# A change to a kernel

A Trainium2 kernel in raw Bass. Each change is traced through the code before it is run; then its result is given, and at the end why.

## The inputs

From the reference program:

~~~python
D_MODEL = 1024
BATCH = 1
SEQ = 256
DEPTH = 1
CHUNK = 64
N_META = 16
HEAD_DIM = 64
Q_BLOCK = 128
POOL_WINDOWS = (2, 4, 8, 16)
N_POOL_GROUPS = 4
POOL_WIDTH = D_MODEL // 4
POOL_GROUP = POOL_WIDTH // N_POOL_GROUPS
FOX_HEADS = (3 * D_MODEL // 8) // HEAD_DIM
FOX_WIDTH = FOX_HEADS * HEAD_DIM
SB_HEADS = (3 * D_MODEL // 8) // HEAD_DIM
SB_WIDTH = SB_HEADS * HEAD_DIM
MIX_WIDTH = POOL_WIDTH + FOX_WIDTH + SB_WIDTH
IN_WIDTH = POOL_WIDTH + 3 * FOX_WIDTH + FOX_HEADS + 3 * SB_WIDTH
IN_SPLITS = (
    POOL_WIDTH,
    POOL_WIDTH + FOX_WIDTH,
    POOL_WIDTH + 2 * FOX_WIDTH,
    POOL_WIDTH + 3 * FOX_WIDTH,
    POOL_WIDTH + 3 * FOX_WIDTH + FOX_HEADS,
    POOL_WIDTH + 3 * FOX_WIDTH + FOX_HEADS + SB_WIDTH,
    POOL_WIDTH + 3 * FOX_WIDTH + FOX_HEADS + 2 * SB_WIDTH,
)
D_FF = ((8 * D_MODEL // 3 + 255) // 256) * 256
EPS = 1e-6
DEPTH_2 = 2
D_FF_2 = 4 * D_MODEL
CONV_CH = D_MODEL // 2
CONV_WIDTH = 31
ATTN_HEAD_DIM = 64
MOBA_BLOCK = 256
def setup_inputs(seed=0):
    out = dict(first_inputs(seed))
    for name, value in second_inputs(seed + 1).items():
        if name != "x":
            out[name + "_2"] = value
    return out
def setup_inputs(seed=0):
    import zlib
    import numpy as np
    out = dict(_drawn_inputs(seed))
    spreads = {}
    factors = {'mix_norm_2': 2.914,
     'ab_ln_g_2': 13.902,
     'ab_ln_b_2': 29.233,
     'c_conv_b_2': 22.279,
     'c_b_r_2': 64.0,
     'c_b_i_2': 28.981,
     'mlp_norm_2': 5.035}
    for name, (base, spread) in spreads.items():
        noise = np.random.default_rng([zlib.crc32(name.encode()), seed]).standard_normal(out[name].shape)
        drawn = base * np.exp(spread * noise) if base else spread * noise
        out[name] = __import__('jax').numpy.asarray(drawn.astype(out[name].dtype))
    for name, factor in factors.items():
        out[name] = (out[name] * factor).astype(out[name].dtype)
    return out
~~~

## The kernel

This version passes the check below. Parts that the changes do not touch are left out, as marked.

~~~python
from contextlib import ExitStack
import concourse.bass as bass
from concourse import mybir
F32 = mybir.dt.float32
F32R = mybir.dt.float32r
ALU = mybir.AluOpType
ACT = mybir.ActivationFunctionType
AX = mybir.AxisListType.X
P = 128
DM = 1024
KC = DM // P
SEQ = 256
NMETA = 16
T1 = NMETA + SEQ
# ... lines 15 to 22 left out
CONV_T = 31
CONV_C = 4
SHIFTS = 4
CONV_Q = 8
CONV_X = SEQ + SHIFTS * (CONV_Q - 1)
LRU_T = 4
# ... lines 29 to 31 left out
R = 4
LOOKAHEAD = R - 1
FINAL_D = 5
FINAL_PAIRS = 3
WARM_UP = 16
PIECES = KC // 2
IN1 = 0
OUT1 = IN1 + 21
MLP1 = OUT1 + KC
IN2 = MLP1 + 3 * FF1
MLP2 = IN2 + 20 + KC
IN3 = MLP2 + 2 * FF2
OUT3 = IN3 + 16
MLP3 = OUT3 + KC
NSLABS = MLP3 + 2 * FF2
EARLY = tuple(n + i for n in (IN1, MLP1, IN2, MLP2, IN3, MLP3) for i in range(2)) + (IN2 - 1, IN3 - 1)
QF, KF, VF, PU, QS, KS, VS = 0, 3, 6, 9, 11, 14, 17
def in1_scale(d):
    return QSCALE if QF <= d < KF or QS <= d < KS else 1.0
def in1_lo(d):
    return NMETA if QF < d < KF or QS <= d < KS else 0
IN1_ORDER = (QF, KF, VF, QF + 1, KF + 1, VF + 1, QF + 2, KF + 2, VF + 2, PU, PU + 1, QS, KS, KS + 1, VS, QS + 1, KS + 2,
             VS + 1, VS + 2, QS + 2)
FOX_READY = 7
ROW1_SLOT = 14
SB_SCORES, SB_SUMS, SB_VALUES = {8: 0, 11: 1, 14: 2}, {10: 0, 13: 1, 16: 2}, {13: 0, 15: 1, 18: 2}
SB_LN, SB_SP, SB_HI, SB_W = SB_SCORES, {9: 0, 12: 1, 15: 2}, {9: 0, 12: 1, 15: 2}, {11: 0, 14: 1, 17: 2}
FOX_COPY, FOX_STAT, FOX_NORM = {7: 0, 11: 1, 15: 2}, {8: 0, 12: 1, 16: 2}, {10: 0, 13: 1, 17: 2}
# ... lines 60 to 65 stand in the diff
CONV_CHUNK = 3
CAT2_STEP = {12: 0, 13: 1, 15: 2, 16: 3, 17: 4}
OUT2_STEP = {13: 0, 14: 1, 16: 2, 17: 3, 18: 4}
OUT2_ORDER = (4, 5, 6, 0, 1, 2, 3, 7)
LN_MEAN_STEP, LN_VAR_STEP = 9, 10
IN3_ORDER = tuple(range(8, 16)) + tuple(range(8))
E_IN1 = 0
E_MLP1 = E_IN1 + 21
E_IN2 = E_MLP1 + 2 * FF1
E_MLP2 = E_IN2 + 20
E_IN3 = E_MLP2 + FF2
E_MLP3 = E_IN3 + 16
(ACC_OUT1, ACC_MLP1, ACC_OUT2, ACC_MLP2, ACC_OUT3, ACC_MLP3) = range(6)
(A_NORM1, A_MIX1, A_NORM2, A_MIX0, A_CAT2, A_MLP0, A_MIXC, A_LRU, A_MLPC) = range(9)
(F_MIX1, F_CAT2, F_CONV, F_LRU) = range(4)
(N_NORM1, N_NORM2, N_MIX0, N_MLP0, N_MIXC, N_MLPC, N_FINAL) = range(7)
RS0 = (0, 1, 2, 4, 5, 6, 7)
# ... lines 83 to 89 stand in the diff
GAIN = {N_NORM1: COL["norm1"], N_NORM2: COL["norm2"], N_MIX0: G_PROD, N_MLP0: COL["mlp_norm_2"],
        N_MIXC: COL["mix_norm_2"] + KC, N_MLPC: COL["mlp_norm_2"] + KC, N_FINAL: COL["final_norm_2"]}
SBQ = (0, 112, 240)
SBC = (0, 256, 400)
SBN = (256, 144, 16)
SBW = 416
FOX_S, MOBA_S = FOX_HEADS, MOBA_HEADS
FOX_U, MOBA_U = 2 * FOX_S, 2 * MOBA_S
FL_P = HD + FOX_HEADS
FOX_N = (NMETA + P, NMETA + SEQ)
FOX_TILES = ((P, NMETA), (P, P, NMETA))
MOBA_N = (P, 2 * P)
MOBA_TILES = ((P,), (P, P))
def build(nc, slabs, xT, par_in, fbias_in, poolw_in, gatew_in, convw_in, out):
    with ExitStack() as ctx:
        def sb(name, shape, dt=F32):
            return ctx.enter_context(nc.sbuf_tensor(name, shape, dt))
        def sem(name):
            return ctx.enter_context(nc.semaphore(name))
        bank = [ctx.enter_context(nc.psum_tensor(f"bank{i}", [P, 512], F32)) for i in range(8)]
        gemm_bank = bank[0:2]
        acc_bank = bank[2:6]
        stat_bank = bank[6]
        aux_bank = bank[7]
        def half(b, j):
            return b[:, SEQ * (j % 2):SEQ * (j % 2) + SEQ]
        def slot_bank(u):
            return acc_bank[3] if u % 2 else gemm_bank[0]
# ... lines 118 to 125 left out
        af = sb("af", [P, KC, SEQ])
# ... lines 127 to 133 left out
        r1 = sb("r1", [P, SEQ])
        proj = sb("proj", [P, 20, T1])
        hidhi = sb("hidhi", [P, 4, SEQ], F32R)
        hidlo = sb("hidlo", [P, 4, SEQ], F32R)
        tri_r = sb("tri_r", [P, P], F32R)
        ones_r = sb("ones_r", [P, P], F32R)
        par = sb("par", [P, PAR_N + KC])
# ... lines 141 to 147 left out
        dist = sb("dist", [P, 2, SEQ])
# ... lines 149 to 156 left out
        hidg = ssb[:, :, 0:SEQ]
        hidu = prob[:, 0:2, 0:SEQ]
        probT = sb("probT", [P, 2, 3 * P])
        y = sb("y", [P, KC, SEQ])
        hid, hid2 = y[:, 0:2, :], y[:, 2:4, :]
        zpad = sb("zpad", [P, CONV_C, CONV_X + SHIFTS])
        t8 = sb("t8", [P, KC, SEQ])
        cv = t8[:, 0:CONV_C, :]
        n_convw, n_zsh = CONV_C * 4 * CONV_Q * 32, CONV_C * 4 * CONV_X
        shared = sb("shared", [P, n_convw + n_zsh])
        convw = shared[:, 0:n_convw].rearrange("p (k g q m) -> p k g q m", k=CONV_C, g=4, q=CONV_Q)
        zsh = shared[:, n_convw:n_convw + n_zsh].rearrange("p (k g x) -> p k g x", k=CONV_C, g=4)
# ... lines 169 to 182 left out
        pd = first_only(P, 2, SEQ)
        sbz = [first_only(P, 2, SBW) for _ in range(2)]
        sbt, sbs = first_only(P, 2, SBW), first_only(P, 2, SBW)
        sbhi, sblo = (t[:, :, :].rearrange("p a b -> p (a b)")[:, 0:2 * SBW].rearrange("p (a b) -> p a b", a=2)
                      for t in (hidhi, hidlo))
        lam = sb("lam", [P, 4, KC])
        raw_loaded = [sem(f"raw_loaded{s}") for s in range(R)]
        piece_loaded = [[sem(f"piece_loaded{b}_{i}") for i in range(PIECES)] for b in range(2)]
        piece_hi, piece_lo = sem("piece_hi"), sem("piece_lo")
        hi_done, lo_done, slab_used = sem("hi_done"), sem("lo_done"), sem("slab_used")
        gemm_evac, acc_ready, prod_ready = sem("gemm_evac"), sem("acc_ready"), sem("prod_ready")
        x_loaded = [sem(f"x_loaded{i}") for i in range(KC // 2)]
        par_loaded, small_loaded = sem("par_loaded"), sem("small_loaded")
        consts, gprod = sem("consts"), sem("gprod")
        h_ready, h_final = sem("h_ready"), sem("h_final")
        sq_ready, sum_ready, stat_ready, rstd_ready = sem("sq_ready"), sem("sum_ready"), sem("stat_ready"), sem("rstd_ready")
        var2_ready = sem("var2_ready")
        af_ready, ahi_ready, alo_ready = sem("af_ready"), sem("ahi_ready"), sem("alo_ready")
        act_hid, hid_hi, hid_lo = sem("act_hid"), sem("hid_hi"), sem("hid_lo")
        fl_x, fl_ln, cum_ready, cum_t = sem("fl_x"), sem("fl_ln"), sem("cum_ready"), sem("cum_t")
        vT, v_ready = sem("vT"), sem("v_ready")
        s_ready, s_biased, m_ready, p_ready = sem("s_ready"), sem("s_biased"), sem("m_ready"), sem("p_ready")
        p_normed, pT, pT_copied, o_ready = sem("p_normed"), sem("pT"), sem("pT_copied"), sem("o_ready")
        o_copied = sem("o_copied")
        fox_T, fox_T_copied = sem("fox_T"), sem("fox_T_copied")
        z_ready, z_masked, z_ln, l_ready, r_ready = (sem("z_ready"), sem("z_masked"), sem("z_ln"), sem("l_ready"),
                                                     sem("r_ready"))
        sb_ones, sb_hi, sb_lo, sb_sq = sem("sb_ones"), sem("sb_hi"), sem("sb_lo"), sem("sb_sq")
        sb_stat, sb_std = sem("sb_stat"), sem("sb_std")
        r_masked, w_ready, sbo_ready, sbo_copied = sem("r_masked"), sem("w_ready"), sem("sbo_ready"), sem("sbo_copied")
        pool_d, pool_mixed = sem("pool_d"), sem("pool_mixed")
# ... lines 214 to 220 stand in the diff
        lam_ln, lam_ready, tap0 = sem("lam_ln"), sem("lam_ready"), sem("tap0")
        lru_sum, lru_gate, lru_exp, lru_aa, lru_m2 = sem("lru_sum"), sem("lru_gate"), sem("lru_exp"), sem("lru_aa"), sem("lru_m2")
        lru_root, lru_gelu, lru_ix, pad0 = sem("lru_root"), sem("lru_gelu"), sem("lru_ix"), sem("pad0")
        dve_chain, act_chain, pool_chain = sem("dve_chain"), sem("act_chain"), sem("pool_chain")
        scaled, fin_ready, stored = sem("scaled"), sem("fin_ready"), sem("stored")
        gatew = vtok[:, :, :].rearrange("p a b -> p (a b)")[:, 0:2 * DM].rearrange("p (g c t) -> p g c t", g=2, c=KC)
        flat = proj[:, :, :].rearrange("p c t -> p (c t)")
        sb_bank = (aux_bank, gemm_bank[1])
        sbo_bank = (half(gemm_bank[0], 0), half(gemm_bank[0], 1), half(aux_bank, 0))
        sbs_bank = (half(gemm_bank[0], 0), half(gemm_bank[0], 1), half(aux_bank, 1))
        consts_done = 13
        def hid_buf(f, last):
            return 2 if f == last else f % 2
        def row_operand(s, k):
            if s == A_LRU and k < 2:
                return hidhi[:, k, :], hidlo[:, k, :]
            return ahi[:, k, NMETA:], alo[:, k, NMETA:]
        block = ctx.enter_context(nc.Block())
        @block.sync
        def _(sp):
            sp.dma_start(h[:, 0:2, :], xT[:, 0:2, :]).then_inc(x_loaded[0], 16)
            for i in range(PIECES):
                for b in range(2):
                    sp.dma_start(raw[:, b, 2 * i:2 * i + 2, :], slabs[b][:, 2 * i:2 * i + 2, :]).then_inc(piece_loaded[b][i], 16)
            for s in range(2, R):
                sp.dma_start(raw[:, s, :, :], slabs[s]).then_inc(raw_loaded[s], 16)
            with sp.Fori(1, NSLABS // R) as it:
                for s in range(R):
# ... lines 249 to 258 left out
        def _(pool):
# ... lines 260 to 267 left out
            def pair_sums(i, lo=NMETA, n=KC // 2):
                for j in range(n):
                    pool.wait_ge(sq_ready, KC * i + 2 * j + 2)
                    a, b = sq[:, 2 * j, lo:], sq[:, 2 * j + 1, lo:]
                    pool.tensor_tensor(t8[:, j, :] if i == N_MIX0 else a, a, b, ALU.add).then_inc(sum_ready, 1)
# ... lines 273 to 282 left out
            step(pool.memset(block64[:, :], 0.0))
            step(pool.memset(block64[0:HD, 0:HD], 1.0))
            step(pool.memset(block64[HD:P, HD:P], 1.0))
            pool.memset(zero6[:, :], 0.0).then_inc(consts, 1)
            step(pool.memset(tri[:, :], 1.0))
            select(tri[:, :], ALU.is_ge, 0.0, 0, [[-1, P]], 1)
            step(pool.memset(fmask[:, :, :], 0.0))
            select(fmask[:, :, :], ALU.is_ge, -BIG, NMETA, [[P, 2], [-1, T1]], 1)
            step(pool.memset(sbneg[:, :], 0.0))
            for i in range(3):
                select(sbneg[:, SBC[i]:SBC[i] + SBN[i]], ALU.is_gt, -BIG, NMETA + SBQ[i] - P * i, [[1, SBN[i]]], -1)
            step(pool.iota(dist[:, :, :], pattern=[[P, 2], [-1, SEQ]], base=0, channel_multiplier=1,
                           allow_small_or_imprecise_dtypes=True))
            select(dist[:, :, :], ALU.is_ge, BIG, 0, [[P, 2], [-1, SEQ]], 1)
            step(pool.memset(zpad[:, :, CONV_T - 1 + SEQ:], 0.0))
            pool.memset(zpad[:, :, 0:CONV_T - 1], 0.0).then_inc(consts, 1)
            pool.wait_ge(gemm_evac, E_IN1 + 2 + IN1_ORDER.index(PU + 1))
            u_ = proj[:, PU:PU + 2, :]
            step(pool.tensor_tensor(win[:, :, 1:], u_[:, :, 1:], u_[:, :, 0:T1 - 1], ALU.add))
            step(pool.tensor_tensor(win2[:, :, 3:], win[:, :, 3:], win[:, :, 1:T1 - 2], ALU.add))
            step(pool.tensor_tensor(win[:, 1, 7:], win2[:, 1, 7:], win2[:, 1, 3:T1 - 4], ALU.add))
            pool.tensor_tensor(win2[:, 1, 15:], win[:, 1, 15:], win[:, 1, 7:T1 - 8], ALU.add).then_inc(pool_d, 1)
            pair_sums(N_NORM2)
            for k in range(CONV_C):
                pool.dma_start(convw[:, k, :, :, :], convw_in[:, k, :, :, :]).then_inc(convw_loaded, 16)
            pair_sums(N_MIX0)
            for i in range(CONV_C):
                k = GLU_ORDER[i]
# ... lines 311 to 316 stand in the diff
                        pool.dma_start(zsh[32 * s:32 * s + 32, k, g, :], zpad[32 * g:32 * g + 32, k, s:s + CONV_X])\
                            .then_inc(z_shifted[i], 16)
            pool.wait_ge(o_ready, FOX_S + MOBA_S)
            for g in range(2):
                pool.dma_start(gatew[:, g, :, :], gatew_in[g]).then_inc(gatew_loaded, 16)
            pair_sums(N_MLP0)
            pair_sums(N_MIXC)
            for j in range(KC):
                pool.wait_ge(lru_gate, 2 * j + 2)
                pool.tensor_tensor(y[:, j, :], y[:, j, :], af[:, j, :], ALU.mult).then_inc(lru_ix, 1)
            for j in range(KC):
                pool.wait_ge(lru_exp, j + 1)
                pool.tensor_tensor(sq[:, j, NMETA:], proj[:, 8 + j, NMETA:], proj[:, 8 + j, NMETA:], ALU.mult).then_inc(lru_aa, 1)
            pair_sums(N_MLPC)
            pair_sums(N_FINAL, n=FINAL_PAIRS)
        @block.scalar
        def _(act):
            chain = [0]
            def link(ins):
                chain[0] += 1
                ins.then_inc(act_chain, 1)
                act.wait_ge(act_chain, chain[0])
            act.dma_start(par[:, 0:PAR_N], par_in).then_inc(par_loaded, 16)
            for c in range(2, KC, 2):
                act.dma_start(h[:, c:c + 2, :], xT[:, c:c + 2, :]).then_inc(x_loaded[c // 2], 16)
            act.dma_start(fbias[:, :], fbias_in).then_inc(small_loaded, 16)
            act.dma_start(poolw[:, :, :], poolw_in).then_inc(small_loaded, 16)
            def split(n, q=0):
# ... lines 345 to 356 left out
            def residual_hi(i, lo=NMETA):
                for k in range(KC):
                    act.wait_ge(h_ready, KC * (i - 1) + k + 1)
                    if i < N_FINAL:
                        g = GAIN[i] + k
                        act.activation(ahi[:, k, lo:], h[:, k, lo:], ACT.Copy, scale=par[:, g:g + 1]).then_inc(ahi_ready, 1)
# ... lines 363 to 369 left out
            def inverse_root(dst, tmp, src, n, least=eps):
                link(act.activation(tmp, src, ACT.Ln, bias=least[:, 0:1], scale=1.0 / n))
# ... lines 372 to 382 left out
            def probabilities(s, s0, keys):
                for hd in range(2):
# ... lines 385 to 388 left out
                    elif s >= 2:
# ... lines 390 to 411 left out
            for i in range(PIECES):
                act.wait_ge(x_loaded[i], 16)
                for k in (2 * i, 2 * i + 1):
                    g = GAIN[N_NORM1] + k
                    act.activation(ahi[:, k, :], h[:, k, :], ACT.Copy, scale=par[:, g:g + 1]).then_inc(ahi_ready, 1)
# ... lines 417 to 425 left out
            for n in range(IN1, IN1 + FOX_READY + 1):
                split_ahead(n)
                if n == IN1 + 2:
                    act.wait_ge(fl_x, 1)
                    link(act.activation(lf[:, 1, :], lf[:, 0, :], ACT.Abs))
                    link(act.activation(lf[:, 2, :], lf[:, 1, :], ACT.Exp, scale=-1.0))
# ... lines 432 to 437 left out
            for u in range(ROW1_SLOT + KC):
# ... lines 439 to 443 left out
                elif u >= ROW1_SLOT:
# ... lines 445 to 486 left out
                if u in SB_LN:
# ... lines 488 to 491 left out
                    link(act.activation(sbt, sbz[p % 2], ACT.Abs))
                    link(act.activation(sbt, sbt, ACT.Exp, scale=-1.0))
# ... lines 494 to 499 left out
            norm_factor(N_NORM2, stat_bank[:, 0:SEQ])
# ... lines 501 to 524 left out
            inverse_root(rstd[:, NMETA:], std[:, NMETA:], std[:, NMETA:], DM, eps2).then_inc(rstd_ready, 1)
            act.wait_ge(rstd_ready, RS0[N_MIX0] + 1)
            inverse_root(r1[:, :], std[:, NMETA:], half(stat_bank, 0), DM).then_inc(rstd_ready, 1)
            for i in range(len(IN2_FIRST)):
                split_ahead(IN2 + i)
                if i in (1, 3, 5, 7):
                    k = GLU_ORDER[i // 2]
                    act.wait_ge(gemm_evac, E_IN2 + i + 1)
                    act.activation(sq[:, k, NMETA:], proj[:, 4 + k, NMETA:], ACT.Sigmoid).then_inc(glu, 1)
            exp_ln_tables()
            n = IN2 + len(IN2_FIRST)
            for u in range(MOBA_U + 3):
                if u in IN2_STEP or u in OUT2_STEP:
                    split_ahead(n)
                    n += 1
                if u == max(IN2_STEP) + 1:
                    act.wait_ge(slab_used, OUT2)
                    operand_hi(A_CAT2, F_CAT2, CAT2_STEP[u])
                if u % 2 == 0:
                    if 1 <= u // 2 <= MOBA_S:
                        transposed(u // 2 - 1, FOX_S, moba_copies)
                    if u % 4 == 0 and u < MOBA_U:
                        pair = u // 4
                        act.wait_ge(vT, 7 + pair)
                        act.activation(vtok[:, 0:2, P * pair:P * pair + P],
                                       acc_bank[2][:, 0:2 * P].rearrange("p (g d) -> p g d", g=2), ACT.Copy).then_inc(v_ready, 1)
                    if u // 2 < MOBA_S:
                        probabilities(u // 2, FOX_S, MOBA_N)
                if u >= 6 and u % 4 == 2:
# ... lines 554 to 562 stand in the diff
                        act.wait_ge(ln_dev, k + 1)
                        act.activation(sq[:, k, NMETA:], cv[:, k, :], ACT.Square).then_inc(ln_sq, 1)
                if u == LN_VAR_STEP:
                    act.wait_ge(ln_var, 1)
                    inverse_root(r1[:, :], std[:, NMETA:], half(acc_bank[3], 1), CONV_C * P).then_inc(ln_std, 1)
                if u == MOBA_U:
                    for k in range(CONV_C):
                        g, b = COL["ab_ln_g_2"] + k, COL["ab_ln_b_2"] + k
                        act.wait_ge(ln_norm, k + 1)
                        act.activation(af[:, CONV_CHUNK + k, :], cv[:, k, :], ACT.Silu, scale=par[:, g:g + 1], bias=par[:, b:b + 1])\
                            .then_inc(af_ready, 1)
                if u in CAT2_STEP and u > max(IN2_STEP) + 1:
                    operand_hi(A_CAT2, F_CAT2, CAT2_STEP[u])
            for i in range(max(CAT2_STEP.values()) + 1, KC):
                operand_hi(A_CAT2, F_CAT2, i)
                split_ahead(OUT2 + i)
            exp_ln_tables()
            link(act.activation(lam[:, 0, :], par[:, COL["c_lambda_2"]:COL["c_lambda_2"] + KC], ACT.Abs))
            link(act.activation(lam[:, 1, :], lam[:, 0, :], ACT.Exp, scale=-1.0))
            act.activation(lam[:, 2, :], lam[:, 1, :], ACT.Ln, bias=1.0).then_inc(lam_ln, 1)
            residual_hi(N_MLP0)
            squares()
            split_early(MLP2)
            norm_factor(N_MLP0, stat_bank[:, 0:SEQ])
            def squared_relu(f, n, e0, q=0, row=True):
                split_ahead(n, q)
                act.wait_ge(gemm_evac, e0 + f + 1 + 2 * q)
                if f == 2:
# ... lines 591 to 609 left out
            norm_factor(N_MIXC, stat_bank[:, 0:SEQ])
            def gates(k):
                act.wait_ge(lru_sum, k + 1)
                for g, (dst, name) in enumerate(((sq[:, k, NMETA:], "c_b_r_2"), (y[:, k, :], "c_b_i_2"))):
                    b = COL[name] + k
                    act.activation(dst, half(acc_bank[k % 4], g), ACT.Sigmoid, bias=par[:, b:b + 1]).then_inc(lru_gate, 1)
# ... lines 616 to 622 left out
            for i in range(2 * KC):
                if IN3 + i < OUT3 - 1:
                    split_ahead(IN3 + i)
                if i < KC:
                    w, b = COL["c_conv_w_2"] + KC * (LRU_T - 1) + i, COL["c_conv_b_2"] + i
                    act.wait_ge(gemm_evac, E_IN3 + i + 1)
                    act.activation(af[:, i, :], proj[:, 8 + i, NMETA:], ACT.Identity, scale=par[:, w:w + 1],
                                   bias=par[:, b:b + 1]).then_inc(tap0, 1)
# ... lines 631 to 655 left out
            norm_factor(N_MLPC, stat_bank[:, 0:SEQ])
            squared_relu_mlp(MLP3, E_MLP3)
            residual_hi(N_FINAL)
            for k in range(FINAL_D, KC):
                g = GAIN[N_FINAL] + k
                act.activation(af[:, k, :], h[:, k, NMETA:], ACT.Copy, scale=par[:, g:g + 1]).then_inc(scaled, 1)
            norm_factor(N_FINAL, stat_bank[:, 0:SEQ])
        @block.vector
        def _(dve):
            chain = [0]
            def link(ins):
                chain[0] += 1
                ins.then_inc(dve_chain, 1)
                dve.wait_ge(dve_chain, chain[0])
# ... lines 670 to 685 left out
            def residual_lo(i, s, k, lo=NMETA):
                g = GAIN[i] + k
                dve.wait_ge(ahi_ready, KC * s + k + 1)
                dve.scalar_tensor_tensor(alo[:, k, lo:], h[:, k, lo:], par[:, g:g + 1], ahi[:, k, lo:].bitcast(F32),
                                         ALU.mult, ALU.subtract).then_inc(alo_ready, 1)
            def acc_add(m, n, i, s):
                for j in range(KC):
# ... lines 693 to 696 left out
                    dve.tensor_tensor(h[:, j, NMETA:], half(acc_bank[j // 2], j), h[:, j, NMETA:], ALU.add)\
# ... lines 698 to 701 left out
            def take(n, src, d, scale=1.0, lo=NMETA, ahead=True):
                dve.wait_ge(slab_used, n + 1)
                dve.scalar_tensor_tensor(proj[:, d, lo:], src[:, lo:T1], scale, rstd[:, lo:],
                                         ALU.mult, ALU.mult).then_inc(gemm_evac, 1)
# ... lines 706 to 718 left out
            def normalized(s, s0, keys):
                n, u = keys[s % 2], 2 * s
                dve.wait_ge(p_ready, 2 * (s0 + s) + 2)
                link(dve.reciprocal(rinv[:, u:u + 2], rsum[:, u:u + 2]))
                for hd in range(2):
                    pr = prob[:, 2 * (s % 2) + hd, 0:n]
                    dve.tensor_scalar(pr, pr, rinv[:, u + hd:u + hd + 1], None, ALU.mult).then_inc(p_normed, 1)
# ... lines 726 to 732 left out
            g0, g1 = COL["final_norm"], COL["mix_norm_2"]
            dve.tensor_tensor(par[:, G_PROD:G_PROD + KC], par[:, g0:g0 + KC], par[:, g1:g1 + KC], ALU.mult).then_inc(gprod, 1)
            link(dve.tensor_tensor(gg[:, :], par[:, g0:g0 + KC], par[:, g0:g0 + KC], ALU.mult))
# ... lines 736 to 751 left out
            dve.tensor_tensor(lf[:, 4, :], gemm_bank[0][0:FL_P, 0:T1], rstd[0:FL_P, :], ALU.mult).then_inc(gemm_evac, 1)
            dve.wait_ge(gemm_evac, E_IN1 + 1)
            dve.tensor_scalar(lf[:, 0, :], lf[:, 4, :], fbias[:, 0:1], None, ALU.add).then_inc(fl_x, 1)
            split_ahead(IN1)
            for n in range(IN1 + 1, IN1 + FOX_READY + 1):
                d = IN1_ORDER[n - IN1 - 1]
                take(n, in1_bank(n - IN1), d, in1_scale(d), in1_lo(d))
                if n == IN1 + 5:
                    dve.wait_ge(fl_ln, 1)
                    link(dve.scalar_tensor_tensor(lf[:, 1, :], lf[:, 0, :], 0.0, lf[:, 3, :], ALU.min, ALU.subtract))
                    dve.wait_ge(consts, consts_done)
                    dve.tensor_tensor_scan(cum[:, :], lf[:, 1, :], zero6[:, :], 0.0, ALU.add, ALU.add).then_inc(cum_ready, 1)
                if n in (IN1 + 6, IN1 + 7):
                    for k in range(4 * (n - IN1 - 6), 4 * (n - IN1 - 5)):
                        dve.tensor_scalar(gmat[:, k, :], ones[:, :], gg[:, k:k + 1], None, ALU.mult).then_inc(gprod, 1)
            def fox_bias(s, hd, dst):
                t, n = s % 2, FOX_N[s % 2]
                c = FOX_HEADS * t + 2 * (s // 2) + hd
                return dve.scalar_tensor_tensor(dst, acc_bank[hd][:, 0:n], cumT[:, c:c + 1], fmask[:, t, 0:n],
                                                ALU.add, ALU.add)
            dve.wait_ge(cum_t, 1)
            dve.tensor_scalar(cumT[:, :], aux_bank[:, 0:2 * FOX_HEADS], 1.0, None, ALU.mult).then_inc(cum_t, 1)
            dve.wait_ge(cum_t, 2)
            def head_norm(k):
                g = COL["fox_out_gain"] + k
                dve.scalar_tensor_tensor(af[:, 2 + k, :], y[:, 2 + k, :], par[:, g:g + 1], sq[:, k, NMETA:],
                                         ALU.mult, ALU.mult).then_inc(af_ready, 1)
            for u in range(ROW1_SLOT + KC):
# ... lines 780 to 789 left out
                if u in SB_SCORES:
# ... lines 791 to 794 left out
                    for hd in range(2):
                        ins = dve.tensor_tensor(sbz[p % 2][:, hd, :], sb_bank[hd][:, 0:SBW], sbneg[:, :], ALU.add)
                    ins.then_inc(z_masked, 1)
                if u in SB_SP:
# ... lines 799 to 802 left out
                    dve.scalar_tensor_tensor(sbs, sbz[p % 2], 0.0, sbt, ALU.max, ALU.add).then_inc(l_ready, 1)
# ... lines 804 to 809 left out
                if u == 7:
                    dve.wait_ge(pool_mixed, 1)
                    for c in range(2):
                        g = COL["pool_scale"] + c
                        dve.tensor_scalar(af[:, c, :], half(aux_bank, c), par[:, g:g + 1], None, ALU.mult).then_inc(af_ready, 1)
# ... lines 815 to 823 left out
                if u == 6:
                    dve.wait_ge(pool_d, 1)
                    for w, buf, p0, c in ((2, win, 0, 0), (4, win2, HD, 0), (8, win, 0, 1), (16, win2, HD, 1)):
                        ins = dve.scalar_tensor_tensor(pd[p0:p0 + HD, c, :], buf[p0:p0 + HD, c, NMETA:], 1.0 / w,
                                                       proj[p0:p0 + HD, PU + c, NMETA:], ALU.mult, ALU.subtract)
# ... lines 829 to 837 left out
            def swiglu(f, n, q=0, row=True):
                dve.wait_ge(slab_used, n + 1 + 12 * q)
                src = aux_bank if f == 1 else gemm_bank[0]
                dve.tensor_tensor(hidg[:, f % 2, :], src[:, NMETA:T1], rstd[:, NMETA:], ALU.mult).then_inc(gemm_evac, 1)
                split_ahead(n, 3 * q)
                dve.wait_ge(slab_used, n + 2 + 12 * q)
                dve.tensor_tensor(hidu[:, f % 2, :], gemm_bank[1][:, NMETA:T1], rstd[:, NMETA:], ALU.mult).then_inc(gemm_evac, 1)
                dve.wait_ge(gemm_evac, E_MLP1 + 2 * f + 2 + 8 * q)
                dve.wait_ge(act_hid, f + 1 + 4 * q)
                dve.tensor_tensor(hid2[:, f % 2, :], hidu[:, f % 2, :], hid[:, f % 2, :], ALU.mult).then_inc(prod_ready, 1)
                dve.wait_ge(hid_hi, f + 1 + 4 * q)
                b = hid_buf(f, FF1 - 1)
                dve.tensor_tensor(hidlo[:, b, :], hid2[:, f % 2, :], hidhi[:, b, :].bitcast(F32),
                                  ALU.subtract).then_inc(hid_lo, 1)
                split_ahead(n + 1, 3 * q)
                if f >= 1 and row:
                    split_ahead(n + 2, 3 * q)
            swiglu(0, MLP1)
            swiglu(1, MLP1 + 2)
            with dve.Fori(0, (FF1 - 6) // 4) as it:
                for j in range(4):
                    swiglu(2 + j, MLP1 + 5 + 3 * j, it)
            swiglu(FF1 - 4, IN2 - 13)
            swiglu(FF1 - 3, IN2 - 10)
            swiglu(FF1 - 2, IN2 - 7, row=False)
            swiglu(FF1 - 1, IN2 - 5)
            split_ahead(IN2 - 2)
            acc_add(ACC_MLP1, IN2 - 1, N_MIX0, A_MIX0)
            split_early(IN2)
            dve.wait_ge(stat_ready, N_MIX0 + 1)
            link(dve.tensor_scalar(std[:, NMETA:], half(stat_bank, 0), EPS, None, ALU.mult))
            dve.tensor_tensor(std[:, NMETA:], half(stat_bank, 1), std[:, NMETA:], ALU.add).then_inc(var2_ready, 1)
            dve.wait_ge(rstd_ready, RS0[N_MIX0] + 1)
            def final_residual(k):
                if k == 0:
                    dve.wait_ge(rstd_ready, RS0[N_MIX0] + 2)
# ... lines 874 to 881 stand in the diff
            def alibi_bias(s, hd, dst):
                t, n = s % 2, MOBA_N[s % 2]
                slope = 2.0 ** (-8.0 * (2 * (s // 2) + hd + 1) / MOBA_HEADS)
                return dve.scalar_tensor_tensor(dst, dist[:, t, 0:n], -slope, gemm_bank[hd][:, 0:n],
                                                ALU.mult, ALU.add)
            n = IN2 + len(IN2_FIRST)
            for u in range(MOBA_U + 3):
                if u == max(IN2_STEP) + 1:
                    operand_lo(A_CAT2, CAT2_STEP[u])
                    split_ahead(OUT2 - 1)
                softmax_slot(u, MOBA_S, FOX_S, MOBA_N, alibi_bias)
                if u == LN_VAR_STEP + 1:
                    dve.wait_ge(ln_std, 1)
                    for k in range(CONV_C):
                        dve.tensor_tensor(cv[:, k, :], cv[:, k, :], r1[:, :], ALU.mult).then_inc(ln_norm, 1)
                if u in IN2_STEP:
                    c = IN2_STEP[u]
                    take(n, acc_bank[n % 2], c, QSCALE if 8 <= c < 12 else 1.0, ahead=n < OUT2 - 1)
                    n += 1
                if u in OUT2_STEP:
                    split_ahead(n)
# ... lines 903 to 910 stand in the diff
            for i in range(max(CAT2_STEP.values()) + 1, KC):
                operand_lo(A_CAT2, i)
                split_ahead(OUT2 + i)
            acc_add(ACC_OUT2, MLP2 - 1, N_MLP0, A_MLP0)
            split_early(MLP2)
            dve.wait_ge(rstd_ready, RS0[N_MLP0] + 1)
            def squared_relu(f, n, e0, m0, q=0, row=True):
                dve.wait_ge(slab_used, n + 1 + 4 * q)
                dve.scalar_tensor_tensor(hid[:, f % 2, :], col_bank(f)[:, NMETA:T1], 0.0, rstd[:, NMETA:],
                                         ALU.max, ALU.mult).then_inc(gemm_evac, 1)
                split_ahead(n, q)
                dve.wait_ge(gemm_evac, e0 + f + 1 + 2 * q)
                dve.tensor_tensor(hid2[:, f % 2, :], hid[:, f % 2, :], hid[:, f % 2, :], ALU.mult).then_inc(prod_ready, 1)
                dve.wait_ge(prod_ready, m0 + f + 1 + 2 * q)
                dve.wait_ge(hid_hi, m0 + f + 1 + 2 * q)
                b = hid_buf(f, FF2 - 1)
                dve.tensor_tensor(hidlo[:, b, :], hid2[:, f % 2, :], hidhi[:, b, :].bitcast(F32),
                                  ALU.subtract).then_inc(hid_lo, 1)
                if f >= 2 and row:
                    split_ahead(n + 1, q)
            def squared_relu_mlp(base, e0, m0):
                for f in range(3):
                    squared_relu(f, base + f, e0, m0)
                split_ahead(base + 4)
                with dve.Fori(0, (FF2 - 5) // 2) as it:
                    for j in range(2):
                        squared_relu(3 + j, base + 5 + 2 * j, e0, m0, it)
                squared_relu(FF2 - 3, base + 2 * FF2 - 7, e0, m0)
# ... lines 939 to 942 left out
            link(dve.memset(proj[:, 8:16, NMETA - LRU_T + 1:NMETA], 0.0))
            dve.wait_ge(lam_ln, 1)
            c = COL["c_lambda_2"]
            link(dve.tensor_scalar(lam[:, 0, :], par[:, c:c + KC], -1.0, 0.0, ALU.mult, ALU.max))
            link(dve.tensor_tensor(lam[:, 1, :], lam[:, 0, :], lam[:, 2, :], ALU.add))
            dve.tensor_scalar(lam[:, 3, :], lam[:, 1, :], -LRU_C, None, ALU.mult).then_inc(lam_ready, 1)
# ... lines 949 to 951 left out
            def decay_steps(js):
                for j in js:
                    dve.wait_ge(lru_aa, j + 1)
                    dve.scalar_tensor_tensor(sq[:, j, NMETA:], sq[:, j, NMETA:], 1.0, t8[:, j, :], ALU.add, ALU.mult)\
                       .then_inc(lru_m2, 1)
            def recur(j):
                dve.wait_ge(lru_root, j + 1)
                dve.wait_ge(lru_ix, j + 1)
                link(dve.tensor_tensor(y[:, j, :], y[:, j, :], sq[:, j, NMETA:], ALU.mult))
                link(dve.tensor_tensor_scan(t8[:, j, :], proj[:, 8 + j, NMETA:], y[:, j, :], 0.0, ALU.mult, ALU.add))
            for i, c in enumerate(IN3_ORDER):
# ... lines 963 to 966 left out
                if 1 <= i <= KC:
                    k = i - 1
                    dve.wait_ge(tap0, k + 1)
                    for t in range(LRU_T - 1):
                        w = COL["c_conv_w_2"] + KC * t + k
                        x0 = NMETA - LRU_T + 1 + t
                        ins = dve.scalar_tensor_tensor(af[:, k, :], proj[:, 8 + k, x0:x0 + SEQ], par[:, w:w + 1],
                                                       af[:, k, :], ALU.mult, ALU.add)
                        if t < LRU_T - 2:
                            link(ins)
# ... lines 977 to 981 left out
            def gated_output(j):
                dve.wait_ge(lru_gelu, j + 1)
                dve.tensor_tensor(af[:, j, :], t8[:, j, :], proj[:, j, NMETA:], ALU.mult).then_inc(af_ready, 1)
# ... lines 985 to 999 left out
            for k in range(FINAL_D):
                g = GAIN[N_FINAL] + k
                ins = dve.tensor_scalar(af[:, k, :], h[:, k, NMETA:], par[:, g:g + 1], None, ALU.mult)
            link(ins)
            dve.wait_ge(rstd_ready, RS0[N_FINAL] + 1)
            dve.wait_ge(scaled, KC - FINAL_D)
            for k in range(0, KC, 2):
                dve.tensor_tensor(y[:, k:k + 2, :], af[:, k:k + 2, :],
                                  rstd[:, NMETA:].rearrange("p (a t) -> p a t", a=1).broadcast_to((P, 2, SEQ)),
                                  ALU.mult).then_inc(fin_ready, 1)
        @block.tensor
        def _(pe):
# ... lines 1012 to 1153 left out
            def fox_values(s):
# ... lines 1155 to 1160 left out
                elif pair >= 1:
# ... lines 1162 to 1189 left out
            def sb_values(p):
# ... lines 1191 to 1193 left out
                for j in range(3):
                    m = P if j < 2 else NMETA
                    for hd in range(2):
                        b = HD * hd
                        ins = pe.matmul(sbo_bank[p][b:b + HD, SBQ[j]:SEQ], vtok[0:m, j, FOX_W + P * p + b:FOX_W + P * p + b + HD],
# ... lines 1199 to 1201 left out
            for u in range(ROW1_SLOT + KC):
# ... lines 1203 to 1215 left out
                if u == 7:
# ... lines 1217 to 1219 left out
                    for g in range(4):
                        b, c = HD * (g % 2), g // 2
                        ins = pe.matmul(aux_bank[b:b + HD, SEQ * c:SEQ * c + SEQ], poolw[b:b + HD, c, :],
# ... lines 1223 to 1270 left out
            first_columns(MLP1, A_NORM2)
            stats(N_NORM2)
            gate_up(1, MLP1 + 2)
            hidden_row(0, MLP1 + 4, 0, first=True)
            with pe.Fori(0, (FF1 - 6) // 4) as it:
                for j in range(4):
                    gate_up(2 + j, MLP1 + 5 + 3 * j, it)
                    hidden_row(1 + j, MLP1 + 7 + 3 * j, it * 4 + 1 + j, it * 3)
            gate_up(FF1 - 4, IN2 - 13)
            hidden_row(FF1 - 5, IN2 - 11, FF1 - 5)
            gate_up(FF1 - 3, IN2 - 10)
            hidden_row(FF1 - 4, IN2 - 8, FF1 - 4)
            gate_up(FF1 - 2, IN2 - 7)
            gate_up(FF1 - 1, IN2 - 5)
            hidden_row(FF1 - 3, IN2 - 3, FF1 - 3)
            last_rows(FF1 - 2, IN2 - 2, FF1 - 2)
            first_columns(IN2, A_MIX0)
            stats(N_MIX0)
            for i in range(2, len(IN2_FIRST)):
                if i > 2:
                    pe.wait_ge(gemm_evac, E_IN2 + i - 1)
                column(IN2 + i, col_bank(i))
            n, taken = IN2 + len(IN2_FIRST), E_IN2 + len(IN2_FIRST)
            def moba_bank(pair):
                pe.wait_ge(v_ready, 7 + pair)
                if pair >= 1:
                    pe.wait_ge(af_ready, KC * F_CAT2 + pair)
            def conv_half(i, part):
                k = GLU_ORDER[i]
# ... lines 1300 to 1307 stand in the diff
                                        zsh[:, k, g, SHIFTS * q:SHIFTS * q + SEQ], start=(q == 0), stop=(q == CONV_Q - 1),
                                        skip_group_check=True)
                if part == 1:
                    ins.then_inc(conv_summed, 1)
            for u in range(MOBA_U + 3):
                new_pair = u % 4 == 0 and u < MOBA_U
                if new_pair:
                    pe.wait_ge(gemm_evac, taken - (1 if u else 0))
                s = u // 2
                if u % 2 == 0:
                    if s < MOBA_S:
                        pair_scores(s, FOX_S, 8, 12, NMETA, MOBA_N, gemm_bank)
                    if 1 <= s <= MOBA_S:
                        pair_transposes(s - 1, FOX_S, MOBA_TILES, lambda hd, j: stat_bank[:, SEQ * hd + P * j:SEQ * hd + P * j + P])
                elif 1 <= s <= MOBA_S:
                    pe.wait_ge(pT_copied, s)
                    if s % 2:
                        moba_bank(s // 2)
                    pair_values(s - 1, MOBA_TILES, aux_bank)
                if new_pair:
                    pe.wait_ge(gemm_evac, taken)
                    for g in range(2):
                        ins = pe.transpose(acc_bank[2][:, P * g:P * g + P],
                                           proj[:, 16 + u // 4, NMETA + P * g:NMETA + P * g + P], ident[:, :])
                    ins.then_inc(vT, 1)
                if u in IN2_STEP:
                    pe.wait_ge(gemm_evac, taken - 1)
                    column(n, acc_bank[n % 2])
                    n, taken = n + 1, taken + 1
                if u in OUT2_STEP:
                    if OUT2_STEP[u] == 0:
# ... lines 1339 to 1348 stand in the diff
                if u == LN_VAR_STEP:
                    pe.wait_ge(ln_sq, CONV_C)
                    for k in range(CONV_C):
                        ins = pe.matmul(half(acc_bank[3], 1), ones[:, :], sq[:, k, NMETA:], start=(k == 0),
                                        stop=(k == CONV_C - 1))
                    ins.then_inc(ln_var, 1)
            for i in range(max(OUT2_STEP.values()) + 1, KC):
                operand_row(OUT2, A_CAT2, i)
            def squared_relu_mlp(base, e0, m0, s, i):
                first_columns(base, s)
                stats(i)
                column(base + 2, col_bank(2))
                hidden_row(0, base + 3, m0, first=True)
                hidden_row(1, base + 4, m0 + 1)
                def column_and_row(f, n, q=0):
                    pe.wait_ge(gemm_evac, q * 2 + (e0 + f - 1))
                    column(n, gemm_bank[f % 2], q)
                    hidden_row(f - 1, n + 1, q * 2 + (m0 + f - 1), q)
                with pe.Fori(0, (FF2 - 5) // 2) as it:
                    for j in range(2):
                        column_and_row(3 + j, base + 5 + 2 * j, it)
                column_and_row(FF2 - 3, base + 2 * FF2 - 7)
                for f in (FF2 - 2, FF2 - 1):
                    pe.wait_ge(gemm_evac, e0 + f - 1)
                    column(base + FF2 - 3 + f, gemm_bank[f % 2])
                hidden_row(FF2 - 3, base + 2 * FF2 - 3, m0 + FF2 - 3)
                last_rows(FF2 - 2, base + 2 * FF2 - 2, m0 + FF2 - 2)
            squared_relu_mlp(MLP2, E_MLP2, FF1, A_MLP0, N_MLP0)
# ... lines 1377 to 1397 left out
def lay_out(a, np):
# ... lines 1399 to 1435 left out
    convw = np.zeros((SHIFTS, 32, CONV_C, 4, CONV_Q, 32), np.float32)
    for t in range(CONV_T):
        for c in range(32):
            convw[t % SHIFTS, c, :, :, t // SHIFTS, c] = a["ab_conv_w_2"][0, t].reshape(CONV_C, 4, 32)[:, :, c]
    return {
        "slabs": np.stack(s).reshape(NSLABS, P, KC, P),
        "xT": np.ascontiguousarray(x.T.reshape(KC, P, T1).transpose(1, 0, 2)),
        "par": np.ascontiguousarray(np.concatenate([a[name].reshape(-1, P) for name, _ in PAR]).T),
# ... lines 1444 to 1446 left out
        "convw": convw.reshape(P, CONV_C, 4, CONV_Q, 32),
    }
def kernel(**inputs):
# ... lines 1450 to 1455 left out
    out = nc.dram_tensor("out", (P, KC, SEQ), F32, kind="ExternalOutput").ap()
    build(nc, *args, out)
    r = run(nc, [arrays], core_ids=[0])
    return np.ascontiguousarray(r.results[0]["out"].transpose(2, 1, 0)).reshape(1, SEQ, DM)
~~~

## The check

Each version is built for the chip and then run in the instruction-level simulator with its race detector on. The run must end, and the outputs must be finite and agree with the reference within bounds. A version can fail by a data race, a semaphore race, a deadlock, NaN or inf, wrong values, a read of memory that it has not written, or a refusal by the build. The simulator fills memory that was never written with NaN and refuses most reads of bytes that still belong to an earlier tile.

## Change 1, to the kernel above

~~~diff
--- before.py
+++ after.py
@@ -60,6 +60,7 @@
 SB_COPY, SB_STAT, SB_NORM = {14: 0, 16: 1, 18: 2}, {15: 0, 17: 1, 19: 2}, {17: 0, 19: 1, 20: 2}
 IN2_FIRST = (0, 4, 2, 6, 1, 5, 3, 7, 8, 12, 16)
 GLU_ORDER = (0, 2, 1, 3)
+TAPS_COLUMN, TAPS_SLOT = {6: 2, 7: 2, 8: 2, 9: 2, 10: 2}, (3, 3, 3, 3, 3, 2, 2, 2)
 IN2_STEP = {1: 9, 2: 13, 3: 17, 4: 10, 6: 14, 7: 18, 8: 11, 10: 15, 11: 19}
 OUT2 = IN2 + 20
 PAIR_CHUNK = (0, 1, 2, 7)
@@ -83,7 +84,7 @@
 PAR = (("norm1", KC), ("norm2", KC), ("final_norm", KC), ("mix_norm_2", 2 * KC), ("mlp_norm_2", 2 * KC),
        ("final_norm_2", KC), ("c_conv_b_2", KC), ("c_b_r_2", KC), ("c_b_i_2", KC), ("c_lambda_2", KC),
        ("pool_scale", 2), ("fox_out_gain", 3), ("sb_out_gain", 3), ("ab_ln_g_2", CONV_C), ("ab_ln_b_2", CONV_C),
-       ("c_conv_w_2", LRU_T * KC))
+       ("c_conv_w_2", LRU_T * KC), ("ab_conv_w_2", CONV_T * CONV_C))
 COL = {name: sum(n for _, n in PAR[:i]) for i, (name, _) in enumerate(PAR)}
 PAR_N = sum(n for _, n in PAR)
 G_PROD = PAR_N
@@ -214,7 +215,7 @@
         hsq, hstat, hstd = sem("hsq"), sem("hstat"), sem("hstd")
         glu, z_pad, convw_loaded = sem("glu"), sem("z_pad"), sem("convw_loaded")
         z_shifted = [sem(f"z_shifted{i}") for i in range(CONV_C)]
-        conv_summed, conv = sem("conv_summed"), sem("conv")
+        conv_summed, conv, conv_taps = sem("conv_summed"), sem("conv"), sem("conv_taps")
         ln_mean, ln_dev, ln_sq, ln_var = sem("ln_mean"), sem("ln_dev"), sem("ln_sq"), sem("ln_var")
         ln_std, ln_norm = sem("ln_std"), sem("ln_norm")
         gatew_loaded = sem("gatew_loaded")
@@ -311,6 +312,8 @@
                 pool.wait_ge(glu, i + 1)
                 pool.tensor_tensor(zpad[:, k, CONV_T - 1:CONV_T - 1 + SEQ], proj[:, k, NMETA:], sq[:, k, NMETA:], ALU.mult)\
                     .then_inc(z_pad, 1)
+                if i == 0:
+                    continue
                 pool.wait_ge(z_pad, i + 1)
                 for s in range(SHIFTS):
                     for g in range(4):
@@ -554,9 +557,9 @@
                     pair = u // 4 - 1
                     act.wait_ge(o_ready, FOX_S + 2 * pair + 2)
                     act.activation(af[:, PAIR_CHUNK[pair], :], aux_bank[:, 0:SEQ], ACT.Copy).then_inc(af_ready, 1)
-                if 2 <= u <= 2 * CONV_C and u % 2 == 0:
-                    i = u // 2 - 1
-                    act.wait_ge(conv_summed, i + 1)
+                if 2 <= u <= 2 * CONV_C - 2 and u % 2 == 0:
+                    i = u // 2
+                    act.wait_ge(conv_summed, i)
                     act.activation(cv[:, GLU_ORDER[i], :], half(acc_bank[3], i), ACT.Copy).then_inc(conv, 1)
                 if u == LN_MEAN_STEP:
                     for k in range(CONV_C):
@@ -874,8 +877,25 @@
                 g = COL["final_norm"] + k
                 dve.scalar_tensor_tensor(h[:, k, NMETA:], h[:, k, NMETA:], par[:, g:g + 1], r1[:, :],
                                          ALU.mult, ALU.mult).then_inc(h_final, 1)
+            def taps(t0, n):
+                k = GLU_ORDER[0]
+                if t0 == 0:
+                    dve.wait_ge(z_pad, 1)
+                for t in range(t0, t0 + n):
+                    w = COL["ab_conv_w_2"] + CONV_C * t + k
+                    z = zpad[:, k, t:t + SEQ]
+                    if t == 0:
+                        link(dve.tensor_scalar(cv[:, k, :], z, par[:, w:w + 1], None, ALU.mult))
+                    elif t < CONV_T - 1:
+                        link(dve.scalar_tensor_tensor(cv[:, k, :], z, par[:, w:w + 1], cv[:, k, :], ALU.mult, ALU.add))
+                    else:
+                        dve.scalar_tensor_tensor(cv[:, k, :], z, par[:, w:w + 1], cv[:, k, :], ALU.mult, ALU.add)\
+                           .then_inc(conv_taps, 1)
+                return t0 + n
+            tap = 0
             for i, c in enumerate(IN2_FIRST):
                 take(IN2 + i, col_bank(i), c, QSCALE if 8 <= c < 12 else 1.0)
+                tap = taps(tap, TAPS_COLUMN.get(i, 0))
                 if i < 4:
                     final_residual(2 * i)
                     final_residual(2 * i + 1)
@@ -903,8 +923,11 @@
                     n += 1
                 if u in CAT2_STEP and u > max(IN2_STEP) + 1:
                     operand_lo(A_CAT2, CAT2_STEP[u])
+                if u < len(TAPS_SLOT):
+                    tap = taps(tap, TAPS_SLOT[u])
                 if u == LN_MEAN_STEP:
                     dve.wait_ge(ln_mean, 1)
+                    dve.wait_ge(conv_taps, 1)
                     for k in range(CONV_C):
                         dve.scalar_tensor_tensor(cv[:, k, :], half(acc_bank[3], 0), -1.0 / (CONV_C * P), cv[:, k, :],
                                                  ALU.mult, ALU.add).then_inc(ln_dev, 1)
@@ -1300,8 +1323,8 @@
                 if part == 0:
                     pe.wait_ge(convw_loaded, 16 * CONV_C)
                     pe.wait_ge(z_shifted[i], 16 * 4 * SHIFTS)
-                    if i >= 1:
-                        pe.wait_ge(conv, i)
+                    if i >= 2:
+                        pe.wait_ge(conv, i - 1)
                 for q in range(part * CONV_Q // 2, (part + 1) * CONV_Q // 2):
                     for g in range(4):
                         ins = pe.matmul(half(acc_bank[3], i)[32 * g:32 * g + 32, :], convw[:, k, g, q, :],
@@ -1339,10 +1362,11 @@
                         pe.wait_ge(v_ready, 10)
                     operand_row(OUT2, A_CAT2, OUT2_STEP[u])
                     n += 1
-                if 1 <= u <= 2 * CONV_C:
-                    conv_half((u - 1) // 2, (u - 1) % 2)
+                if 1 <= u <= 2 * CONV_C - 2:
+                    conv_half((u + 1) // 2, (u - 1) % 2)
                 if u == LN_MEAN_STEP:
-                    pe.wait_ge(conv, CONV_C)
+                    pe.wait_ge(conv, CONV_C - 1)
+                    pe.wait_ge(conv_taps, 1)
                     for k in range(CONV_C):
                         ins = pe.matmul(half(acc_bank[3], 0), ones[:, :], cv[:, k, :], start=(k == 0), stop=(k == CONV_C - 1))
                     ins.then_inc(ln_mean, 1)
~~~

### Trace

1. The diff, in order.
 - Constants: `TAPS_COLUMN` gives 2 taps at columns 6 to 10; `TAPS_SLOT` has eight entries.
 - `PAR` gains `("ab_conv_w_2", 124)`, so `PAR_N` and `G_PROD` move.
 - New semaphore `conv_taps`.
 - Pool: for `i == 0`, a `continue` skips the shift DMAs into `zsh` and the `z_pad` wait.
 - ACT: the copies of `acc_bank[3]` into `cv` run at u = 2, 4, 6, for chunks i = 1..3.
 - DVE: new `taps`, called after each `take` of `IN2_FIRST` and in slots u < 8. It reads `zpad` and `par` and writes `cv[:, 0, :]`. There is a `conv_taps` wait at u = 9.
 - PE: `conv_half` runs for i = 1..3 with new `conv` thresholds; the mean waits on `conv` 3 and `conv_taps` 1.

2. Parameter columns. `a[name].reshape(-1, P)` of 31 rows of 512 channels gives row 4t + k, which matches `w = COL[...] + CONV_C * t + k`. `lay_out` takes `a["ab_conv_w_2"][0, t].reshape(CONV_C, 4, 32)`, so channel 128k + 32g + c has the same order. `GAIN` and `COL` are computed from `PAR`, and `par` is sized `PAR_N + KC`. Growth is 496 bytes per partition. The load `par[:, 0:PAR_N]` covers the new columns.

3. Tap arithmetic. The old path reads `zsh` at `SHIFTS * q` with shift s, so tap t = 4q + s reads `zpad[x + t]`. The new operand `zpad[:, k, t:t + SEQ]` is the same window. At t = 30 it covers columns 30 to 285, which are exactly the data columns. The count is 5 x 2 = 10, then 5 x 3 + 3 x 2 = 21, total 31. The last tap falls at u = 7 and increments `conv_taps` once.

4. PE and ACT counts. `conv_half((u + 1) // 2, (u - 1) % 2)`: u = 1 gives (1, 0), u = 2 gives (1, 1), u = 3 gives (2, 0), u = 6 gives (3, 1). `conv_summed` reaches 1, 2, 3. ACT at u = 2, 4, 6 waits for 1, 2, 3 and raises `conv` to 1, 2, 3. PE waits for `conv` 1 before i = 2 and 2 before i = 3, so each read of `acc_bank[3]` ends before the next write to that bank. At the mean, `conv` 3 is waited for. Does a matmul meet an ACT read in one bank, which the Trainium skill's PSUM page calls a collision error? These thresholds exclude it. Chunks 1..3 keep their `z_shifted[i]` loads.

5. `cv[:, 0, :]` is `t8[:, 0, :]`. Pool writes it in `pair_sums(N_MIX0)` and the statistics matmuls read it. DVE has `dve.wait_ge(stat_ready, N_MIX0 + 1)` and reads both halves of `stat_bank` before the IN2 columns, so an early tap does not overtake that use. Inside the chain every tap but the last goes through `link`, which waits on `dve_chain`. This matches the Trainium skill's VectorE page, which says the pipeline drain does not make a same-engine read-after-write safe. The last tap is covered by `conv_taps`, waited for by PE and DVE before `cv` is read or rewritten.

6. When does DVE first wait on `z_pad`? The lines are
 `tap = 0`, then in the loop `take(IN2 + i, ...)` and `tap = taps(tap, TAPS_COLUMN.get(i, 0))`, with
 `if t0 == 0:` / `dve.wait_ge(z_pad, 1)` placed ahead of the `for t` loop.
 For i = 0 the call is `taps(0, 0)`. There is no early return for n = 0. The condition looks at `t0` only, so the wait is emitted directly after the first `take`. The same happens at i = 1..6, since `tap` stays 0 until i = 6 issues two taps. The wait was apparently meant for i = 6, but its first occurrence is at i = 0.

7. What can raise `z_pad` to 1? In the printed code, only Pool's product into `zpad`, behind `pool.wait_ge(glu, i + 1)`, that is `glu` ≥ 1 for i = 0. `glu` is raised by the ACT sigmoid. That instruction is reached at `i in (1, 3, 5, 7)`, first at i = 1, behind `act.wait_ge(gemm_evac, E_IN2 + i + 1)` = `E_IN2 + 2`.

8. What is `gemm_evac` when DVE stops? The base is tested against neighbours. PE holds column i > 2 for `E_IN2 + i - 1`, and sets `taken = E_IN2 + 11` after eleven columns. Thus `E_IN2` is the count before any IN2 column. `take` of i = 0 adds 1, giving `E_IN2 + 1`. The value `E_IN2 + 2` comes from the `take` of i = 1, which sits on DVE after the `z_pad` wait. The data say the same: ACT reads `proj[:, 4, ...]`, and `IN2_FIRST[1]` = 4 is written by that second `take`.

9. Could another increment let ACT through? The printed `gemm_evac` increments are all on DVE. The constants `E_MLP1`, `E_IN2` and `E_MLP2` account for exactly the evacuations of each phase, so a spare one would already upset the thresholds. Earlier `glu` or `z_pad` increments do not appear in the printed lines either, and Pool's i = 0 product is its first on `z_pad`.

10. The cycle follows: DVE at column 0 waits for `z_pad` 1; Pool waits for `glu` 1; ACT waits for `gemm_evac` `E_IN2 + 2`; that increment is DVE's next column. The ACT, Pool and DVE streams are in order, so nothing moves ahead. PE also stops: its i = 3 column waits for `E_IN2 + 2`.

11. Weighing. Parameter layout, tap windows, bank order and the alias with `t8` all close. The remaining fault does not depend on timing: the empty call `taps(0, 0)` puts the wait ahead of the work that feeds it. No NaN or wrong value is reached before it, because the kernel stops early in the IN2 phase. The forecast is a deadlock.

Verdict before the run: it deadlocks (chance of passing: 3 in 100).

### Result

The version deadlocked.

~~~text
DeadlockException: Deadlock detected!
simulate(): machine quiescent with 8 timeline(s) still parked — deadlock:
  Core 0: DVE waits for PL, PL waits for ACT, ACT waits for DVE.
  The program has branches, so an instruction said to be still to come may never run.
  Core 0: DVE is stuck at I-2208 (EventSemaphore, just before kernel.py:878): z_pad (Sem179) is 0 and must be >= 1. PL I-213 (TensorTensor, kernel.py:313) would add 1, but PL is stuck at it; 3 more instructions would add to it.
  Core 0: PL is stuck at I-213 (TensorTensor, kernel.py:313): glu (Sem178) is 0 and must be >= 1. ACT I-936 (Activation, kernel.py:536) would add 1, but ACT is stuck at it; 3 more instructions would add to it.
  Core 0: ACT is stuck at I-936 (Activation, kernel.py:536): gemm_evac (Sem117) is 66 and must be >= 67. DVE I-2212 (TensorScalarPtr, kernel.py:707) would add 1, but comes 3 instructions after I-2208, where DVE is stuck; 50 more instructions would add to it.
  Core 0: PE is stuck at I-5179 (EventSemaphore, just before kernel.py:1037): gemm_evac (Sem117) is 66 and must be >= 67. DVE I-2212 (TensorScalarPtr, kernel.py:707) would add 1, but comes 3 instructions after I-2208, where DVE is stuck; 50 more instructions would add to it.
  Core 0: SP is stuck at I-7684 (FusedRegOps, just before kernel.py:251): lo_done (Sem115) is 100 and must be >= 101. DVE I-2219 (TensorTensor, kernel.py:675) would add 1, but comes 7 instructions after I-2208, where DVE is stuck; 78 more instructions would add to it.
~~~

## Trying a fix

Steps 6 to 10 of the trace found this fault. The message agrees: DVE, at `z_pad` 0, is in the empty call `taps(0, 0)` after the first `take`; `glu` is 0 on Pool, and ACT and PE see `gemm_evac` 66, need 67, which is `E_IN2 + 2`.

~~~diff
--- before.py
+++ after.py
@@ -880,5 +880,5 @@
             def taps(t0, n):
                 k = GLU_ORDER[0]
-                if t0 == 0:
+                if t0 == 0 and n > 0:
                     dve.wait_ge(z_pad, 1)
                 for t in range(t0, t0 + n):
~~~

The `z_pad` wait is now emitted only at column 6, after seven calls of `take`, so `E_IN2 + 2` is reached and ACT can release Pool. The taps still start behind the wait, and the 31 taps and their counts are unchanged. The entries of `TAPS_SLOT` are all above zero, so no other empty call matters. What remains is a second fault behind the deadlock, in the `t8` alias or a left-out wait; the printed order speaks against one. Chance of passing: 88 in 100.

The patched version passed the check.

The run confirms that the guard `n > 0` removes the deadlock and that the taps pass at their present places in the simulator; the patched version was not run on a chip. The patch cures the fault and gives up no tap or overlap of the change. Another place to mend is the top of `taps`, where an early return of `t0` for `n` = 0 would do the same.

## Why change 1 failed

The rule comes from the code and the message: a wait must not precede, on its own in-order stream, the instruction that its producer needs. In the kernel before change 1, DVE had no printed wait on `z_pad`, and in the printed lines the eleven columns of `IN2_FIRST` did not depend on Pool's product; PE met it only later, through `z_shifted` in `conv_half`. The Trainium skill's page on debugging hangs names unsatisfiable semaphore waits as a cause, so a chip would hang too (not run).

The trace in hindsight. The forecast was right. Step 6 decided it by running `taps(0, 0)` by hand, and steps 7, 8 and 10, which hold, closed the cycle. The counts hold as well: `FF1` is 2816 / 128 = 22, so `E_IN2` is 21 + 44 = 65, and the taps total 10 + 15 + 6 = 31. The message settles step 9's doubt about spare increments, since none had let ACT or Pool through. The pass of the patched version agrees with steps 2 to 5 in the simulator. Step 5's ordering of `t8` leans partly on the left-out body of `stats`.

To carry over. When a helper that emits a semaphore wait is called from a loop with a count that can be zero, run its first call by hand and check that the wait's producers need nothing queued later on the waiting engine.
